# A change to a kernel

A Trainium2 kernel in raw Bass. Each change is traced through the code before it is run; then its result is given, and at the end why.

## The inputs

From the reference program:

~~~python
D_MODEL = 1024
BATCH = 1
SEQ = 2048
DEPTH = 2
CHUNK = 64
N_MIXERS = 2
N_ATTN_LAYERS = (DEPTH + 1) // 2
N_RNN_LAYERS = DEPTH // 2
ATTN_HEADS = 16
ATTN_HEAD_DIM = D_MODEL // ATTN_HEADS
ATTN_WIDTH = ATTN_HEADS * ATTN_HEAD_DIM
Q_BLOCK = 128
RNN_WIDTH = D_MODEL
RNN_BLOCK_WIDTH = 256
RNN_BLOCKS = RNN_WIDTH // RNN_BLOCK_WIDTH
CONV_WIDTH = 4
LRU_C = 8.0
DEEPNORM_ALPHA = (2.0 * DEPTH) ** 0.25
DEEPNORM_BETA = (8.0 * DEPTH) ** -0.25
LN_EPS = 1e-5
kernel_name = "fox_rglru_deepnorm_hybrid"
_drawn_inputs = setup_inputs
def setup_inputs(seed: int = 0) -> dict:
    key = jax.random.key(seed)
    ks = jax.random.split(key, 16)
    nA, nR = N_ATTN_LAYERS, N_RNN_LAYERS
    f32 = jnp.float32
    x = jax.random.normal(ks[0], (BATCH, SEQ, D_MODEL), f32)
    ln_g = 1.0 + 0.02 * jax.random.normal(ks[1], (DEPTH, D_MODEL), f32)
    ln_b = 0.02 * jax.random.normal(ks[2], (DEPTH, D_MODEL), f32)
    attn_w_in = jax.random.normal(ks[3], (nA, D_MODEL, 4 * ATTN_WIDTH + ATTN_HEADS), f32) * D_MODEL ** -0.5
    attn_b_f = jax.random.uniform(ks[4], (nA, ATTN_HEADS), f32, 1.0, 4.0)
    attn_w_out = jax.random.normal(ks[5], (nA, ATTN_WIDTH, D_MODEL), f32) * (ATTN_WIDTH ** -0.5 * DEEPNORM_BETA)
    rnn_w_in = jax.random.normal(ks[6], (nR, D_MODEL, 2 * RNN_WIDTH), f32) * D_MODEL ** -0.5
    rnn_conv_w = jax.random.normal(ks[7], (nR, CONV_WIDTH, RNN_WIDTH), f32) * CONV_WIDTH ** -0.5
    rnn_conv_b = 0.02 * jax.random.normal(ks[8], (nR, RNN_WIDTH), f32)
    rnn_w_a = jax.random.normal(ks[9], (nR, RNN_BLOCKS, RNN_BLOCK_WIDTH, RNN_BLOCK_WIDTH), f32) * RNN_BLOCK_WIDTH ** -0.5
    rnn_b_a = 0.02 * jax.random.normal(ks[10], (nR, RNN_WIDTH), f32)
    rnn_w_i = jax.random.normal(ks[11], (nR, RNN_BLOCKS, RNN_BLOCK_WIDTH, RNN_BLOCK_WIDTH), f32) * RNN_BLOCK_WIDTH ** -0.5
    rnn_b_i = 0.02 * jax.random.normal(ks[12], (nR, RNN_WIDTH), f32)
    a0 = jax.random.uniform(ks[13], (nR, RNN_WIDTH), f32, 0.9, 0.999)
    rnn_lambda = jnp.log(a0) - jnp.log1p(-a0)
    rnn_w_out = jax.random.normal(ks[14], (nR, RNN_WIDTH, D_MODEL), f32) * (RNN_WIDTH ** -0.5 * DEEPNORM_BETA)
    return {
        "x": x, "ln_g": ln_g, "ln_b": ln_b,
        "attn_w_in": attn_w_in, "attn_b_f": attn_b_f, "attn_w_out": attn_w_out,
        "rnn_w_in": rnn_w_in, "rnn_conv_w": rnn_conv_w, "rnn_conv_b": rnn_conv_b,
        "rnn_w_a": rnn_w_a, "rnn_b_a": rnn_b_a, "rnn_w_i": rnn_w_i, "rnn_b_i": rnn_b_i,
        "rnn_lambda": rnn_lambda, "rnn_w_out": rnn_w_out,
    }
def setup_inputs(seed=0):
    import zlib
    import numpy as np
    out = dict(_drawn_inputs(seed))
    spreads = {}
    factors = {'rnn_conv_b': 5.87, 'rnn_b_a': 64.0, 'rnn_b_i': 55.859}
    for name, (base, spread) in spreads.items():
        noise = np.random.default_rng([zlib.crc32(name.encode()), seed]).standard_normal(out[name].shape)
        drawn = base * np.exp(spread * noise) if base else spread * noise
        out[name] = __import__('jax').numpy.asarray(drawn.astype(out[name].dtype))
    for name, factor in factors.items():
        out[name] = (out[name] * factor).astype(out[name].dtype)
    return out
~~~

## The kernel

This version passes the check below. Parts that the changes do not touch are left out, as marked.

~~~python
import itertools
from contextlib import ExitStack
import concourse.bass as bass
from concourse import mybir
P = 128
BANK = 512
ALU = mybir.AluOpType
ACT = mybir.ActivationFunctionType
F32 = mybir.dt.float32
F32R = mybir.dt.float32r
BF16 = mybir.dt.bfloat16
AX_X = mybir.AxisListType.X
HEADS = 16
HEAD_DIM = 64
CONV_WIDTH = 4
# ... lines 16 to 29 left out
def raw(ap):
    return ap.bitcast(F32)
HELD = {}
def project(nc, stage, x, w, groups, gate_bias=None, cum=None):
# ... lines 34 to 60 left out
    with ExitStack() as ctx:
# ... lines 62 to 92 left out
        def slot(t):
            if t < 4:
                return raw(stg[:, t, :, :]).rearrange("p a b -> p (a b)")
# ... lines 96 to 104 left out
        def _(sp):
# ... lines 106 to 117 left out
            def store(t):
# ... lines 119 to 125 left out
                if kind == "split":
                    sp.dma_start(dst[:, j * STRIP + m * P:j * STRIP + (m + 1) * P, c * BANK:(c + 1) * BANK]
                                 .rearrange("t p s -> p t s"), raw(stg[:, s, :, :])).then_inc(stored[s], 16)
                elif kind == "rows":
                    hs = STRIP // HEAD_DIM
                    out = dst[q * 2 * P:(q + 1) * 2 * P, j * hs:(j + 1) * hs, :]
                    sp.dma_start(out.rearrange("(t p) h e -> p t (h e)", t=2),
                                 raw(stg[:, s, :, :])).then_inc(stored[s], 16)
                else:
                    sp.dma_start(dst[j * STRIP + m * P:j * STRIP + (m + 1) * P, c * BANK:(c + 1) * BANK],
                                 raw(stg[:, s, 0, :])).then_inc(stored[s], 16)
# ... lines 137 to 163 left out
        def _(pool):
# ... lines 165 to 168 left out
            nc.gpsimd.memset(raw(wf[:, :, :, :]), 0.0).then_inc(f_zero, 1)
# ... lines 170 to 240 left out
        def _(act):
# ... lines 242 to 246 left out
            def evacuate(t):
                kind, _, _, _, g = strips[place(t)[0]]
                func = ACT.Silu if kind == "silu" else ACT.Copy
                scale = -HEAD_DIM ** -0.5 if kind == "split" and g == 0 else 1.0
# ... lines 251 to 253 left out
                out = halves(kind, s)[0] if split_in(kind) else raw(stg[:, s, 0, :])
                nc.scalar.activation(out, source(kind, s), func, scale=scale).then_inc(evac_h, 1)
            def softplus(n):
# ... lines 257 to 267 left out
                nc.scalar.activation(fe, fe, ACT.Exp, scale=-1.0).then_inc(f_act, 1)
# ... lines 269 to 286 left out
        def _(dve):
            def low(t):
                for b in range(2):
                    dve.wait_ge(high_out, 2 * t + b + 1)
                    at = (slice(None), slice(4 * b, 4 * b + 4), slice(t * P, (t + 1) * P))
                    nc.vector.tensor_tensor(xl[at], tps[(2 * t + b) % 4][:, :, :], raw(xh[at]), ALU.subtract)\
                        .then_inc(low_out, 1)
            def split(strip, m, loads):
# ... lines 295 to 302 left out
                nc.vector.tensor_tensor(wl[:, u, :, cols], wst[:, :, cols], raw(wh[:, u, :, cols]), ALU.subtract)\
                    .then_inc(w_split, 1)
            def take_low(t):
# ... lines 306 to 308 left out
                scale = -HEAD_DIM ** -0.5 if kind == "split" and g == 0 else 1.0
# ... lines 310 to 312 left out
                if scale != 1.0:
                    nc.vector.scalar_tensor_tensor(out=lo, in0=source(kind, s), scalar=scale, in1=raw(hi),
                                                   op0=ALU.mult, op1=ALU.subtract).then_inc(evac_l, 1)
                else:
                    nc.vector.tensor_tensor(lo, source(kind, s), raw(hi), ALU.subtract).then_inc(evac_l, 1)
            def split_forget():
# ... lines 319 to 322 left out
                nc.vector.tensor_tensor(wf[:, 1, :, 0:HEADS], wfs[:, :, :], raw(wf[:, 0, :, 0:HEADS]), ALU.subtract)\
                    .then_inc(f_split, 1)
            def forget_sums(n):
                dve.wait_ge(f_act, 3 * n + 3)
                nc.vector.scalar_tensor_tensor(out=fe, in0=fz[n], scalar=0.0, in1=fe, op0=ALU.min,
                                               op1=ALU.subtract).then_inc(f_dve, 1)
# ... lines 329 to 336 left out
                nc.vector.tensor_scalar(f_out[n][2].bitcast(F32R), fcum, -1.0, None, ALU.mult).then_inc(f_dve, 1)
                dve.wait_ge(f_dve, 6 * n + 5)
                nc.vector.tensor_tensor(f_out[n][1], fcum, f_out[n][0], ALU.subtract).then_inc(f_dve, 1)
                dve.wait_ge(f_dve, 6 * n + 6)
                nc.vector.tensor_scalar(f_out[n][3], f_out[n][1], -1.0, None, ALU.mult).then_inc(f_dve, 1)
# ... lines 342 to 371 left out
def attend(nc, stage, qs, ks, vs, gs, cum, ys):
# ... lines 373 to 375 left out
    GT = QT // 2
    GW = 2 * P
    STEPS = 2 * QT
    GROUPS = 2 * GT
    PAIRS = D // HEAD_DIM // 2
# ... lines 381 to 388 left out
    HG = GT // 2
    LAG = 4
    AR = LAG + 2
    ALL = GROUPS * PAIRS
# ... lines 393 to 397 left out
    with ExitStack() as ctx:
# ... lines 399 to 407 left out
        gate = a.sb("gate", [HEAD_DIM, 4, GW])
        low_sum = a.sb("low_sum", [HEAD_DIM, 2, GW])
        scale = a.sb("scale", [HEAD_DIM, 2, HG, GW])
        att = a.sb("att", [HEAD_DIM, AR, GW])
        y = a.sb("y", [HEAD_DIM, GW])
        yh = a.sb("yh", [HEAD_DIM, 2, GW], F32R)
        yl = a.sb("yl", [HEAD_DIM, 2, GW], F32R)
        least = a.sb("least", [P, ROWS, PB])
        den = a.sb("den", [P, 2, 2 * HG])
        rden = a.sb("rden", [P, 2, 2 * HG])
        rden_rows = a.sb("rden_rows", [2 * HG, 2, P])
# ... lines 419 to 424 left out
        inverse_sums = nc.dram_tensor("inverse_sums", (2, HG * GW), F32, kind="Internal").ap()
# ... lines 426 to 432 left out
        gate_loaded = [a.sem(f"gate_loaded{i}") for i in range(4)]
        y_stored = [a.sem(f"y_stored{i}") for i in range(2)]
# ... lines 435 to 445 left out
        scale_loaded = [a.sem(f"scale_loaded{i}") for i in range(2)]
        moved = a.sem("moved")
        summed = a.sem("summed")
        scaled = a.sem("scaled")
        gated = a.sem("gated")
        y_ready = a.sem("y_ready")
        block = ctx.enter_context(nc.Block())
        @block.sync
        def _(sp):
            def head_rows(h):
                return slice(h * HEAD_DIM, (h + 1) * HEAD_DIM) if isinstance(h, int) else bass.ds(h * HEAD_DIM, HEAD_DIM)
            def load_first_head():
                lo, hi, A = slice(0, HEAD_DIM), slice(HEAD_DIM, P), HEAD_DIM
                for c in range(S // BANK):
                    at = slice(c * BANK, (c + 1) * BANK)
                    for dst, src in ((q1[0][lo, at], qs[0, lo, at]), (k1[0][lo, at], ks[0, lo, at]),
                                     (q1[0][hi, at], qs[0, lo, at]), (k1[0][hi, at], ks[1, lo, at]),
                                     (q2[0][lo, at], qs[1, lo, at]), (k2[0][lo, at], ks[0, lo, at])):
                        sp.dma_start(raw(dst), src).then_inc(first_rows[c], 16)
                    if c == 0:
                        sp.wait_ge(ones_ready, 2)
                    for dst, k in ((q2[0][A + 2:A + 4, at], 2), (k2[0][A:A + 2, at], 0)):
                        sp.dma_start(raw(dst), cum[k:k + 2, 0:1, at].rearrange("k h s -> (k h) s"))\
                            .then_inc(first_rows[c], 16)
                    sp.dma_start(raw(val[0][:, c * PB:(c + 1) * PB, :]),
                                 vs[at, 0:1, :].rearrange("(t p) h e -> p t (h e)", p=P)).then_inc(first_val[c], 16)
                    if c == 0:
                        load_gate(0)
                        load_gate(1)
            def load_head(it, hp):
                h = 2 * it + hp
                rows = head_rows(h)
                one = bass.ds(h, 1) if not isinstance(h, int) else slice(h, h + 1)
                wait(sp, scored, chunks_before(it, QT * (hp + 1)) - CH if hp == 0 else it * CH)
                wait(sp, weighed, it * GROUPS - GT if hp == 0 else it * GROUPS)
                sp.sem_inc(waited, 1)
                lo, hi = slice(0, HEAD_DIM), slice(HEAD_DIM, P)
                A = HEAD_DIM
                for n, (dst, src) in enumerate(((q1[hp][lo, :], qs[0, rows, :]), (q1[hp][hi, :], qs[0, rows, :]),
                                 (k1[hp][lo, :], ks[0, rows, :]), (k1[hp][hi, :], ks[1, rows, :]),
                                 (q2[hp][lo, :], qs[1, rows, :]), (k2[hp][lo, :], ks[0, rows, :]),
                                 (q2[hp][A + 2:A + 4, :], cum[2:4, one, :].rearrange("k h s -> (k h) s")),
                                 (k2[hp][A:A + 2, :], cum[0:2, one, :].rearrange("k h s -> (k h) s")))):
                    if n == 6 and hp and isinstance(it, int) and it == 0:
                        sp.wait_ge(ones_ready, 4)
                    sp.dma_start(raw(dst), src).then_inc(head_loaded[hp], 16)
                sp.dma_start(raw(val[hp][:, :, :]), vs[:, one, :].rearrange("(t p) h e -> p t (h e)", p=P))\
                    .then_inc(val_loaded[hp], 16)
            def load_gate(n):
                h, c = n // GT, n % GT * GW
                wait(sp, gated, 2 * (n - 3))
                sp.dma_start(gate[:, n % 4, :], gs[head_rows(h), c:c + GW]).then_inc(gate_loaded[n % 4], 16)
            def load_scale(f):
                sp.wait_ge(rden_out, f + 1)
                sp.dma_start(inverse_sums[f % 2].rearrange("(e p) -> e p", p=P), rden_rows[:, f % 2, :])\
                    .then_inc(rden_stored, 16)
                wait(sp, gated, 2 * HG * (f - 1))
                sp.wait_ge(rden_stored, 16 * (f + 1))
                sp.dma_start(scale[:, f % 2, :, :].rearrange("p g s -> p (g s)"),
                             inverse_sums[f % 2].partition_broadcast(HEAD_DIM)).then_inc(scale_loaded[f % 2], 16)
            def store_y(n):
                h, c = n // GT, n % GT * GW
                sp.wait_ge(y_ready, n + 1)
                for l, t in enumerate((yh, yl)):
                    sp.dma_start(ys[l, head_rows(h), c:c + GW], raw(t[:, n % 2, :])).then_inc(y_stored[n % 2], 16)
            load_first_head()
            load_head(0, 1)
            for n in range(ALL):
                if n + 2 < ALL:
                    load_gate(n + 2)
                if n == 0:
                    load_scale(0)
                if n % HG == HG - 1 and n + 1 < ALL:
                    load_scale(n // HG + 1)
                store_y(n)
                ahead = n + LAG + 1
                if ahead % GROUPS == 0 and ahead < ALL:
                    load_head(ahead // GROUPS, 1)
                if ahead % GROUPS == GT and ahead // GROUPS + 1 < PAIRS:
                    load_head(ahead // GROUPS + 1, 0)
            for i in range(2):
                sp.wait_ge(y_stored[i], 16 * GROUPS * PAIRS)
        @block.gpsimd
        def _(pool):
            for t in (ident, identb, mask):
                nc.gpsimd.memset(t[:, :], 0.0).then_inc(const_ready, 1)
            pool.wait_ge(const_ready, 3)
            for t in (ident, identb):
                nc.gpsimd.affine_select(out=t[:, :], in_=t[:, :], compare_op=ALU.not_equal, fill=1.0, base=0,
                                        pattern=[[-1, P]], channel_multiplier=1).then_inc(const_ready, 1)
            nc.gpsimd.affine_select(out=mask[:, :], in_=mask[:, :], compare_op=ALU.is_ge, fill=MASKED, base=0,
                                    pattern=[[-1, P]], channel_multiplier=1).then_inc(const_ready, 1)
            def add_halves(n):
                pool.wait_ge(moved, 2 * n + 2)
                nc.gpsimd.tensor_tensor(att[:, n % AR, :], att[:, n % AR, :], low_sum[:, n % 2, :], ALU.add)\
                    .then_inc(summed, 1)
            def finish(n):
                b, f = n % 2, n // HG
                pool.wait_ge(gate_loaded[n % 4], 16 * (n // 4 + 1))
                pool.wait_ge(scale_loaded[f % 2], 16 * (f // 2 + 1))
                nc.gpsimd.tensor_tensor(gate[:, n % 4, :], scale[:, f % 2, n % HG, :], gate[:, n % 4, :], ALU.mult)\
                    .then_inc(scaled, 1)
                wait(pool, y_stored[b], 32 * (n // 2))
                wait(pool, scaled, n + 1)
                wait(pool, summed, n + 1)
                wait(pool, y_ready, n)
                nc.gpsimd.tensor_tensor(yh[:, b, :], att[:, n % AR, :], gate[:, n % 4, :], ALU.mult).then_inc(gated, 1)
# ... lines 553 to 561 stand in the diff
        def _(pe):
            pe.wait_ge(const_ready, 6)
            def score(it, s, j):
                hp, i = s // QT, s % QT
                if isinstance(it, int) and it == 0 and hp == 0:
                    if i % PB == 0 and j == 0:
                        pe.wait_ge(first_rows[i // PB], 128)
                elif i == 0 and j == 0:
                    wait(pe, head_loaded[hp], 128 * (it + hp))
                c = first[s] + j
                w = width(s, j)
                out = sps[c % SB][:, 0:w]
                wait(pe, scores_out, it * CH + c - SB + 1)
                keys = slice(j * BANK, j * BANK + w)
                last = j == n_chunks[s] - 1
                K = HEAD_DIM + 4
                nc.tensor.matmul(out, q1[hp][:, i * P:(i + 1) * P], k1[hp][:, keys], start=True, stop=False)
                mm = nc.tensor.matmul(out, q2[hp][0:K, i * P:(i + 1) * P], k2[hp][0:K, keys], start=False,
                                      stop=not last)
                if last:
                    mm = nc.tensor.matmul(sps[c % SB][:, w - P:w], identb[:, :], mask[:, :], start=False, stop=True)
                mm.then_inc(scored, 1)
            def turn(it, s, j):
                if j == 0:
                    wait(pe, probs_ready, it * STEPS + s + 1)
                c = first[s] + j
                wait(pe, low_out, it * CH + c - TB + 1)
                for k in range(width(s, j) // P):
                    t0 = (j * PB + k) * P
                    mm = nc.tensor.transpose(tps[c % TB][:, k, :], probs[s % ROWS][:, t0:t0 + P], ident[:, :])
                mm.then_inc(turned, 1)
            def weigh(it, g, lo, hi):
                hp, gh, b = g // GT, g % GT, g % 2
                KT = 2 * gh + 2
                if lo == 0:
                    if isinstance(it, int) and it == 0 and hp == 0:
                        if gh % 2 == 0:
                            pe.wait_ge(first_val[gh // 2], 16)
                    elif gh == 0:
                        wait(pe, val_loaded[hp], 16 * (it + hp))
                    wait(pe, low_out, it * CH + first[2 * g + 1] + n_chunks[2 * g + 1])
                    wait(pe, moved, 2 * (it * GROUPS + g - 1))
                    if g % HG == 0:
                        wait(pe, rden_out, (it * GROUPS + g) // HG)
                for kt in range(lo, hi):
                    c0 = P if kt == KT - 1 else 0
                    for t in (ph, pl):
                        mm = nc.tensor.matmul(ops[b][:, 0, c0:GW], val[hp][:, kt, :], t[b][:, kt, c0:GW],
                                              start=(kt == 0 and t is ph), stop=(kt == KT - 1 and t is pl))
                if hi == KT:
                    mm.then_inc(weighed, 1)
                    if g % HG == HG - 2:
                        f = (it * GROUPS + g) // HG
                        wait(pe, rden_ready, f + 1)
                        nc.tensor.transpose(ops[b][0:2 * HG, 1, 0:P], rden[:, f % 2, :], ident[:, :]).then_inc(rden_turned, 1)
            def step(it, s, begun):
                t_it, t_s = (it, s - TURN_LAG) if s >= TURN_LAG else (it - 1, s - TURN_LAG + STEPS)
                g = (s - TURN_LAG - 2) // 2
                w_it, w_g = (it, g) if g >= 0 else (it - 1, g + GROUPS)
                turning = (s >= TURN_LAG or begun) and t_s < STEPS
                weighing = (g >= 0 or begun) and w_g < GROUPS
                KT = 2 * (w_g % GT) + 2
                lo, hi = (0, KT // 2) if (s - TURN_LAG) % 2 == 0 else (KT // 2, KT)
                scoring = s < STEPS
                scores_now = n_chunks[s] if scoring else 0
                parts = max(scores_now + (n_chunks[t_s] if turning else 0), 1)
                turns = n_chunks[t_s] if turning else 0
                order = alternate(scores_now, turns, -1)
                for j in range(parts):
                    if order and order[j][0]:
                        turn(t_it, t_s, order[j][1])
                    elif order:
                        score(it, s, order[j][1])
                    if weighing:
                        k0, k1_ = (lo + (hi - lo) * max(j + d - SKIP, 0) // max(parts - SKIP, 1) for d in range(2))
                        if j + 1 == parts:
                            k1_ = hi
                        if k1_ > k0:
                            weigh(w_it, w_g, k0, k1_)
            for s in range(STEPS):
                step(0, s, False)
            for it in range(1, PAIRS):
                for s in range(STEPS):
                    step(it, s, True)
            for s in range(STEPS, STEPS + 2 + TURN_LAG):
                step(PAIRS - 1, s, True)
        @block.scalar
        def _(act):
            def exps(it, s):
                i, g = s % QT, s // 2
                w = (i + 1) * P
                wait(act, scores_out, it * CH + first[s] + n_chunks[s])
                f = (it * GROUPS + g) // HG
                wait(act, rden_ready, f - 1)
                nc.scalar.activation(probs[s % ROWS][:, 0:w], probs[s % ROWS][:, 0:w], ACT.Exp,
                                     bias=least[:, s % ROWS, n_chunks[s] - 1:n_chunks[s]], scale=-1.0,
                                     accum_out=den[:, f % 2, s % (2 * HG):s % (2 * HG) + 1]).then_inc(probs_ready, 1)
            def high(it, s, j):
                i, g = s % QT, s // 2
                if j == 0:
                    wait(act, weighed, it * GROUPS + g - 1)
                c, n = first[s] + j, width(s, j) // P
                wait(act, turned, it * CH + c + 1)
                nc.scalar.activation(ph[g % 2][:, j * PB:j * PB + n, i % 2 * P:(i % 2 + 1) * P],
                                     tps[c % TB][:, 0:n, :], ACT.Copy).then_inc(high_out, 1)
            def move(it, g):
                n, b = it * GROUPS + g, g % 2
                act.wait_ge(weighed, n + 1)
                if n % HG == HG - 2:
                    f = n // HG
                    act.wait_ge(rden_turned, f + 1)
                    wait(act, rden_stored, 16 * (f - 1))
                    nc.scalar.activation(rden_rows[:, f % 2, :], ops[b][0:2 * HG, 1, 0:P], ACT.Copy).then_inc(rden_out, 1)
                wait(act, summed, n - 1)
                wait(act, gated, 2 * (n - AR + 1))
                nc.scalar.activation(att[:, n % AR, :], ops[b][0:HEAD_DIM, 0, :], ACT.Copy).then_inc(moved, 1)
                nc.scalar.activation(low_sum[:, b, :], ops[b][HEAD_DIM:P, 0, :], ACT.Copy).then_inc(moved, 1)
            def step(it, s, begun):
                def at(d, run):
                    n = s - d
                    if n >= 0 and n < STEPS:
                        run(it, n)
                    elif n < 0 and begun:
                        run(it - 1, n + STEPS)
                at(TURN_LAG, lambda t, n: [high(t, n, j) for j in range(n_chunks[n])])
                at(1, exps)
                if (s - TURN_LAG) % 2 == 0:
                    at(TURN_LAG + 3, lambda t, n: move(t, n // 2))
            for s in range(STEPS):
                step(0, s, False)
            for it in range(1, PAIRS):
                for s in range(STEPS):
                    step(it, s, True)
            for s in range(STEPS, STEPS + 3 + TURN_LAG):
                step(PAIRS - 1, s, False)
        @block.vector
        def _(dve):
            for hp in range(2):
                for t in (q2[hp], k2[hp]):
                    nc.vector.memset(raw(t[HEAD_DIM:HEAD_DIM + 4, :]), 1.0).then_inc(ones_ready, 1)
            def take(it, s, j):
                if j == 0:
                    wait(dve, turned, chunks_before(it, s - ROWS + 1))
                c, w = first[s] + j, width(s, j)
                wait(dve, scored, it * CH + c + 1)
                if j:
                    wait(dve, scores_out, it * CH + c)
                nc.vector.tensor_scalar(probs[s % ROWS][:, j * BANK:j * BANK + w], sps[c % SB][:, 0:w], 1.0,
                                        least[:, s % ROWS, j - 1:j] if j else None, ALU.mult, ALU.min,
                                        accum_out=least[:, s % ROWS, j:j + 1]).then_inc(scores_out, 1)
            def low(it, s, j):
                i, g = s % QT, s // 2
                c, n = first[s] + j, width(s, j) // P
                wait(dve, high_out, it * CH + c + 1)
                at = (slice(None), slice(j * PB, j * PB + n), slice(i % 2 * P, (i % 2 + 1) * P))
                nc.vector.tensor_tensor(pl[g % 2][at], tps[c % TB][:, 0:n, :], raw(ph[g % 2][at]), ALU.subtract)\
                    .then_inc(low_out, 1)
            def invert(it, g):
                f = (it * GROUPS + g) // HG
                if g % HG == HG - 1:
# ... lines 722 to 727 stand in the diff
                    if n >= 0 and n < STEPS:
                        run(it, n)
                    elif n < 0 and begun:
                        run(it - 1, n + STEPS)
                t_it, t_s = (it, s - TURN_LAG) if s >= TURN_LAG else (it - 1, s - TURN_LAG + STEPS)
                turning = (s >= TURN_LAG or begun) and t_s < STEPS
                scores_now = n_chunks[s] if s < STEPS else 0
                turns = n_chunks[t_s] if turning else 0
                for k, (second, j) in enumerate(alternate(scores_now, turns, 1)):
                    if k == 1 and s % 2 == 1:
                        at(2, lambda t, n: invert(t, n // 2))
                    if second:
                        low(t_it, t_s, j)
                    else:
                        take(it, s, j)
            for s in range(STEPS):
                step(0, s, False)
            for it in range(1, PAIRS):
                for s in range(STEPS):
# ... lines 747 to 752 stand in the diff
    w_in = HELD.pop("w_in")
    ys0, w_out0, x0, ln_g0, ln_b0 = HELD.pop("merge")
    S, D = x1.shape
    ys1 = nc.dram_tensor("y_gated", (2, D, S), F32, kind="Internal").ap()
    KC, ST = D // P, S // P
    NC = S // BANK
    BLOCKS = w_a.shape[0]
    CT = 2
    STEPS = BLOCKS * NC
    STRIPS = 4 * BLOCKS
    TILES = STRIPS * NC
    RING = 4
    HALO = CONV_WIDTH - 1
    NPAR = CONV_WIDTH + 4
    KT = D // P
    EARLY = 2 * NC
    LATE = TILES - 2 * NC
    DH = D // BANK
    YW = 2 * P
    WP = 4
    CP = KC // WP
    KEPT = ST // 2
    w_v = w_in.rearrange("(c p) f -> p c f", p=P)
    u_v = us.rearrange("(t p) s -> p t s", p=P)
    g_v = gs.rearrange("(t p) s -> p t s", p=P)
    y_v = ys1.rearrange("l (t p) s -> l p t s", p=P)
    m_y = [y.rearrange("l (c p) s -> p l c s", p=P) for y in (ys0, ys1)]
    m_w = [w.rearrange("(c p) d -> p c d", p=P) for w in (w_out0, w_out)]
    m_x, m_out = (x0, x1), (x1, out)
    m_ln = ((ln_g0, ln_b0), (ln_g, ln_b))
    turns_after = {4: (0,), 5: (1, 2), 6: (3,), 7: (4,), 8: (5,), 9: (6,), 10: (7,)}
    turns_early = {0: (8, 9), 1: (10, 11), 2: (12,), 3: (13, 14), 4: (15,)}
    def place(t):
        if t < EARLY:
            return t % 2, t // 2
        if t >= LATE:
            return STRIPS - 2 + t % 2, (t - LATE) // 2
        return t // NC, t % NC
    def last_tile(strip):
        return EARLY - 2 + strip if strip < 2 else (TILES - 2 + strip % 2 if strip >= STRIPS - 2 else NC * strip + NC - 1)
    def row_tile(strip):
        return strip // 4 * 2 + strip % 2
    def is_gate(strip):
        return strip % 4 >= 2
    def tile_of(strip, c):
        if strip < 2:
            return 2 * c + strip
        return LATE + 2 * c + strip % 2 if strip >= STRIPS - 2 else NC * strip + c
    def chunk_done(c):
        return LATE + 2 * c + 2
    def step_tiles(n):
        if n < STEPS - 4:
            t = NC * (n + 2)
            return (range(t, t + NC), ()) if n < STEPS - 5 else ((t, t + 1), (t + 2, t + 3))
        t = LATE + 2 * (n - STEPS + 4)
        return (t, t + 1), ()
    def load_of(strip):
        return strip + (strip + 1) // 4
    def gate_load_of(j):
        return 5 * j + 3
    with ExitStack() as ctx:
        a = Alloc(nc, ctx, stage)
        xh = a.sb("xh", [P, NC, KC, BANK], F32R)
        with ExitStack() as overlay:
            xl_raw = Alloc(nc, overlay, stage).sb("xl_raw", [P, NC, KC, BANK])
        xl = a.sb("xl", [P, NC, KC, BANK], F32R)
        wst = a.sb("wst", [P, KC, P])
        with ExitStack() as overlay:
            o = Alloc(nc, overlay, stage)
            wh = o.sb("wh", [P, 2, KC, P], F32R)
            wl = o.sb("wl", [P, 2, KC, P], F32R)
        xt1 = a.sb("xt1", [P, RING, D])
        with ExitStack() as overlay:
            o = Alloc(nc, overlay, stage)
            gwh = o.sb("gwh", [P, 2, CT, CT * P], F32R)
            gwl = o.sb("gwl", [P, 2, CT, CT * P], F32R)
        gain = a.sb("gain", [P, D])
        shift = a.sb("shift", [P, D])
        work = a.sb("work", [P, 4, D])
        with ExitStack() as overlay:
# ... lines 833 to 839 left out
        gate = a.sb("gate", [P, CT, BANK])
# ... lines 841 to 855 left out
        yl, yh = a_.bitcast(F32R), q_.bitcast(F32R)
# ... lines 857 to 881 left out
        p_loaded, m_high, m_split, m_products, summed, stat, rooted_rows, inverted, normed, gained, shifted = (
            a.sem(n) for n in ("p_loaded", "m_high", "m_split", "m_products", "summed", "stat", "rooted_rows", "inverted",
# ... lines 884 to 890 left out
        y_stored = a.sem("y_stored")
# ... lines 892 to 918 left out
        gated = a.sem("gated")
# ... lines 920 to 932 left out
        def _(sp):
            def load_y(r, j):
                if r == 0 and j >= 6:
                    sp.wait_ge(m_products, 2 * (j - 2) + 2)
                if r == 1:
                    sp.wait_ge(y_stored, 32 * (STEPS - NC + j // 2 + 1))
# ... lines 939 to 942 left out
                sp.dma_start(raw(m_rows(r, j)), m_y[r][:, :, :, j * YW:(j + 1) * YW]).then_inc(y_loaded[j % 4], 16)
# ... lines 944 to 980 left out
            def load_gate(n):
                wait(sp, y_split, 2 * n)
                stored_through(sp, tile_of(n // NC * 4 + 3, n % NC))
                sp.dma_start(gate[:, :, :], g_v[:, features(n), positions(n)]).then_inc(g_loaded, 16)
            def store_y(n):
                for k, y in enumerate((yh, yl)):
                    sp.wait_ge(y_split, 2 * n + 1 + k)
                    sp.dma_start(y_v[k, :, features(n), positions(n)], raw(y)).then_inc(y_stored, 16)
            for h in range(WP):
# ... lines 990 to 992 left out
                for c in range(h * CP, (h + 1) * CP):
                    for j in range(2):
                        sp.dma_start(raw(m_rows(0, j)[:, :, c, :]), m_y[0][:, :, c, j * YW:(j + 1) * YW])\
# ... lines 996 to 1076 left out
        def _(pool):
            def scale_rows(r, n):
                m = ST * r + n
                pool.wait_ge(normed, m + 1)
                nc.gpsimd.tensor_tensor(residual(r, n), residual(r, n), gain[:, :], ALU.mult).then_inc(gained, 1)
# ... lines 1082 to 1098 left out
        def _(pe):
# ... lines 1100 to 1106 left out
            def merge_tile(r, n):
                j = n // 2
                pe.wait_ge(y_loaded[j % 4], 16 * (j // 4 + (1 if r or j % 4 >= 2 else 0) + (r * (1 if j % 4 < 2 else 2))))
                if r == 0:
                    pe.wait_ge(summed, (n - 4 if n < 6 else n - 2) + 1)
# ... lines 1112 to 1114 left out
                else:
                    pe.wait_ge(summed, ST + n - 1)
# ... lines 1117 to 1133 left out
            def project_tile(t):
# ... lines 1135 to 1137 left out
                if t < RING:
                    pe.wait_ge(summed, ST - 1 + t // 2)
# ... lines 1140 to 1167 left out
            for n in range(RING, ST):
                merge_tile(0, n)
                if n == RING:
                    pe.wait_ge(rows_loaded, 80)
                    pe.wait_ge(summed, RING)
# ... lines 1173 to 1196 left out
        def _(act):
# ... lines 1198 to 1214 left out
            def tap(n):
# ... lines 1216 to 1218 left out
                for t in range(CT):
                    nc.scalar.activation(uc[n % 2][:, t, :], u[:, t, HALO:], ACT.Identity, bias=column(par[:, CB, :], n, t),
                                         scale=column(par[:, CONV_WIDTH - 1, :], n, t)).then_inc(tapped, 1)
            def nonlinear(n):
# ... lines 1223 to 1228 left out
                wait(act, gated, n)
# ... lines 1230 to 1234 left out
                wait(act, y_stored, 32 * n)
                for t in range(CT):
                    nc.scalar.activation(a_[:, t, :], r_[:, t, :], ACT.Exp, scale=column(ndecay, n, t)).then_inc(decayed, 1)
                act.wait_ge(decayed, 2 * CT * n + CT)
                for t in range(CT):
                    nc.scalar.activation(r_[:, t, :], r_[:, t, :], ACT.Tanh, scale=column(decay, n, t)).then_inc(decayed, 1)
# ... lines 1241 to 1246 left out
            for n in range(ST):
                if n == RING + 1:
# ... lines 1249 to 1251 left out
                    nc.scalar.activation(tiny[:, T_EXP, :], tiny[:, T_ABS, :], ACT.Exp, scale=-1.0).then_inc(par_act, 1)
# ... lines 1253 to 1285 left out
        def _(dve):
# ... lines 1287 to 1292 left out
            def weights_low(r, c):
                dve.wait_ge(m_high, KC * r + c + 1)
                nc.vector.tensor_tensor(m_block(r, xl, c), m_block(r, xl_raw, c), raw(m_block(r, xh, c)), ALU.subtract)\
                    .then_inc(m_split, 1)
            def add_rows(r, n):
# ... lines 1298 to 1301 left out
                nc.vector.scalar_tensor_tensor(out=row, in0=row, scalar=ALPHA, in1=m_psum(r, n)[:, :, :],
                                               op0=ALU.mult, op1=ALU.add).then_inc(summed, 1)
                dve.wait_ge(summed, m + 1)
# ... lines 1305 to 1311 left out
            def norm_rows(r, n):
# ... lines 1313 to 1316 left out
                nc.vector.tensor_scalar(residual(r, n), residual(r, n), mean_var[:, b, 0:1], rstd[:, b, 1:2],
                                        ALU.subtract, ALU.mult).then_inc(normed, 1)
            def low(t):
                for b in range(2):
                    dve.wait_ge(high_out, 2 * t + b + 1)
                    at = (slice(None), t // 4, slice(4 * b, 4 * b + 4), slice(t % 4 * P, (t % 4 + 1) * P))
                    nc.vector.tensor_tensor(xl[at], tps((2 * t + b) % 4), raw(xh[at]), ALU.subtract).then_inc(low_out, 1)
            def split(load, hi, lo, landed):
# ... lines 1325 to 1327 left out
                nc.vector.tensor_tensor(lo, wst[:, :, :].rearrange("p c f -> p (c f)"), raw(hi), ALU.subtract)\
# ... lines 1329 to 1338 left out
            def convolve(n):
                for k in range(HALO):
                    for t in range(CT):
# ... lines 1342 to 1347 left out
                        nc.vector.scalar_tensor_tensor(out=uc[n % 2][:, t, :], in0=u[:, t, k:k + BANK],
                                                       scalar=column(par[:, k, :], n, t), in1=uc[n % 2][:, t, :],
                                                       op0=ALU.mult, op1=ALU.add).then_inc(convolved, 1)
            def split_u(n):
# ... lines 1352 to 1355 left out
                nc.vector.tensor_tensor(ul[:, :, :], uc[n % 2][:, :, :], raw(uh[:, :, :]), ALU.subtract).then_inc(u_split, 1)
            def feed(n):
                dve.wait_ge(sig, 2 * CT * (n + 1))
                nc.vector.tensor_tensor(i_, i_, uc[n % 2][:, :, :], ALU.mult).then_inc(inputs, 1)
            def remainder(n):
                dve.wait_ge(squared, n + 1)
                dve.wait_ge(decayed, 2 * CT * (n + 1))
                nc.vector.scalar_tensor_tensor(out=r_, in0=q_, scalar=1.0, in1=r_, op0=ALU.add, op1=ALU.mult)\
                    .then_inc(rest, 1)
            def scan(n):
                dve.wait_ge(rooted, n + 1)
                dve.wait_ge(inputs, n + 1)
                nc.vector.tensor_tensor(i_, i_, r_, ALU.mult).then_inc(fed, 1)
# ... lines 1369 to 1371 left out
                for t in range(CT):
                    nc.vector.tensor_tensor_scan(i_[:, t, :], a_[:, t, :], i_[:, t, :], carry[:, t:t + 1] if n % NC else 0.0,
                                                 ALU.mult, ALU.add).then_inc(scanned, 1)
# ... lines 1375 to 1377 left out
                nc.vector.tensor_tensor(gate[:, :, :], gate[:, :, :], i_, ALU.mult).then_inc(gated, 1)
                dve.wait_ge(gated, n + 1)
                nc.vector.tensor_copy(yh, gate[:, :, :]).then_inc(y_split, 1)
                dve.wait_ge(y_split, 2 * n + 1)
                nc.vector.tensor_tensor(yl, gate[:, :, :], raw(yh), ALU.subtract).then_inc(y_split, 1)
            def parameters():
# ... lines 1384 to 1389 left out
                own(nc.vector.tensor_tensor(T(T_REC), T(T_REC), T(T_SAME), ALU.mult))
                own(nc.vector.tensor_tensor(T(T_REC), T(T_REC), T(T_EXP), ALU.mult))
                own(nc.vector.tensor_scalar(T(T_SP), par[:, LAM, :], -1.0, 0.0, ALU.mult, ALU.max))
                own(nc.vector.tensor_tensor(T(T_SP), T(T_SP), T(T_REC), ALU.add))
                nc.vector.tensor_scalar(decay[:, :], T(T_SP), LRU_C, None, ALU.mult).then_inc(decay_ready, 1)
                nc.vector.tensor_scalar(ndecay[:, :], T(T_SP), -LRU_C, None, ALU.mult).then_inc(decay_ready, 1)
# ... lines 1396 to 1483 left out
~~~

## The check

Each version is built for the chip and then run in the instruction-level simulator with its race detector on. The run must end, and the outputs must be finite and agree with the reference within bounds. A version can fail by a data race, a semaphore race, a deadlock, NaN or inf, wrong values, a read of memory that it has not written, or a refusal by the build. The simulator fills memory that was never written with NaN and refuses most reads of bytes that still belong to an earlier tile.

## Change 1, to the kernel above

~~~diff
--- before.py
+++ after.py
@@ -553,9 +553,8 @@
                 nc.gpsimd.tensor_tensor(y[:, :], att[:, n % AR, :], gate[:, n % 4, :], ALU.mult).then_inc(gated, 1)
                 wait(pool, gated, 2 * n + 2)
                 nc.gpsimd.tensor_tensor(yl[:, b, :], y[:, :], raw(yh[:, b, :]), ALU.subtract).then_inc(y_ready, 1)
-            for n in range(ALL + LAG):
-                if n < ALL:
-                    add_halves(n)
+            for n in range(ALL):
+                add_halves(n)
                 if n >= LAG:
                     finish(n - LAG)
         @block.tensor
@@ -722,6 +721,20 @@
                     wait(dve, probs_ready, it * STEPS + 2 * g + 2)
                     wait(dve, rden_turned, f - 1)
                     nc.vector.reciprocal(rden[:, f % 2, :], den[:, f % 2, :]).then_inc(rden_ready, 1)
+            def finish(n):
+                b, f = n % 2, n // HG
+                dve.wait_ge(gate_loaded[n % 4], 16 * (n // 4 + 1))
+                dve.wait_ge(scale_loaded[f % 2], 16 * (f // 2 + 1))
+                nc.vector.tensor_tensor(gate[:, n % 4, :], scale[:, f % 2, n % HG, :], gate[:, n % 4, :], ALU.mult)\
+                    .then_inc(scaled, 1)
+                dve.wait_ge(y_stored[b], 32 * (n // 2))
+                dve.wait_ge(scaled, n + 1)
+                dve.wait_ge(summed, n + 1)
+                dve.wait_ge(y_ready, n)
+                nc.vector.tensor_tensor(yh[:, b, :], att[:, n % AR, :], gate[:, n % 4, :], ALU.mult).then_inc(gated, 1)
+                nc.vector.tensor_tensor(y[:, :], att[:, n % AR, :], gate[:, n % 4, :], ALU.mult).then_inc(gated, 1)
+                dve.wait_ge(gated, 2 * n + 2)
+                nc.vector.tensor_tensor(yl[:, b, :], y[:, :], raw(yh[:, b, :]), ALU.subtract).then_inc(y_ready, 1)
             def step(it, s, begun):
                 def at(d, run):
                     n = s - d
@@ -747,6 +760,8 @@
                     step(it, s, True)
             for s in range(STEPS, STEPS + 3 + TURN_LAG):
                 step(PAIRS - 1, s, False)
+            for n in range(ALL - LAG, ALL):
+                finish(n)
 def merge(nc, stage, ys, w_out, x, ln_g, ln_b, out):
     HELD["merge"] = (ys, w_out, x, ln_g, ln_b)
 def recur(nc, stage, us, gs, conv_w, conv_b, w_a, b_a, w_i, b_i, lam, w_out, x1, ln_g, ln_b, out):
~~~

### Trace

1. The diff, hunk by hunk.
- Hunk 1 (Pool loop): the range falls from `ALL + LAG` to `ALL`. `add_halves` still runs for every n, while `finish` on Pool now stops at ALL-LAG-1.
- Hunk 2 (Vector): a new `finish(n)` uses `gate`, `scale`, `att`, `y`, `yh`, `yl`. It waits on `gate_loaded`, `scale_loaded`, `y_stored`, `scaled`, `summed`, `y_ready` and `gated`, and increments `scaled`, `gated` and `y_ready`.
- Hunk 3 (Vector tail): `finish(n)` for n in ALL-LAG..ALL-1, after the drain steps.

2. Constants. S = 2048, and QT = S/128 = 16 follows from `load_head`'s use of `QT` row tiles. So GT = 8, GROUPS = 16, HG = 4, PAIRS = 1024/64/2 = 8, ALL = 128, LAG = 4 and AR = 6. Pool finishes 0..123 and Vector finishes 124..127. Pool's trip n = 4 does `add_halves(4)`, `finish(0)`. Trip 64 does `add_halves(64)`, `finish(60)`. Trip 127 does `add_halves(127)`, `finish(123)`. Each n is finished exactly once.

3. Operand legality. `gate`, `scale`, `att`, `y`, `yh` and `yl` are SBUF tiles whose partition extent is HEAD_DIM = 64, all starting at the same partition of their tensors. The width GW is 256 and the operands are fp32 or float32r. The Vector engine adds, multiplies and subtracts two tensors, and no operand is in PSUM. The outputs `yh` and `yl` stay F32R with the fp32 view `raw(yh...)` read back, as on Pool. No new tile is allocated, so space is unchanged. This closes.

4. Can the tail deadlock? Vector enters `finish(124)` after its last `low` and `invert`, so PE's last `weigh` is not held by the new code. `summed >= 125` comes from Pool's `add_halves(124)`. `y_ready >= 124` comes from Pool's `finish(123)`, which follows `add_halves(127)` and its `moved >= 256`. Scalar's `move(127)` waits `gated >= 2*(127-6+1) = 244`, which is Pool's `finish(121)`, and `summed >= 126`. Pool reaches both on trips 125 and 126. No cycle appears.

5. Gates and scales for the tail. `load_gate(124)` waits `gated >= 242`, and `load_gate(127)` waits `gated >= 248`, which is the last total Pool can give (124 * 2). SP issues `load_gate(127)` at n = 125, after `store_y(124)`, which needs `y_ready >= 125` from Vector's `finish(124)`. That Vector call needs gate 124, already loaded. `load_gate(126)` is issued at SP's n = 124, before `store_y(124)`, and waits `gated >= 246`, which Pool supplies. No circular wait exists here.

6. Data of the tail. `y` has a single slot: Pool's `finish(123)` reads it for `yl` and increments `y_ready` to 124. Vector writes `y` only after `y_ready >= 124`. `yh[:, 0]` for n = 124 waits `y_stored[0] >= 32*62 = 1984`, which covers the 62 even stores 0..122. `att` slot 124 % 6 = 4 is covered by `summed >= 125`. Within Vector, `finish(125)` overwrites `y` after `y_ready >= 125`, so the earlier `yl` has completed. `gated >= 2n+2` covers both products. These close.

7. Next, `scaled`. It used to have one incrementing engine, Pool. Pool's `finish(123)` issues its gate product, `.then_inc(scaled, 1)`, then `wait(pool, scaled, n + 1)`, that is `scaled >= 124`. Vector's `finish(124)` issues its own gate product with `.then_inc(scaled, 1)`, before any wait on `scaled`, `summed` or `y_ready`. Is Vector's increment held until Pool's product for 123 is complete and waited for?

8. The two waits ahead of it are tested.
- `gate_loaded[0] >= 16*32 = 512`: the 32nd load into slot 0 is `load_gate(124)`, issued at SP's n = 122. It waits `gated >= 242`, and `store_y(121)` before it waited `y_ready >= 122`. That proves finishes 0..121 only.
- `scale_loaded[1] >= 16*16 = 256`: this is `load_scale(31)`, issued at SP's n = 123 ahead of `store_y(123)`. It waits `rden_out >= 32`, set in `move(126)`, then `gated >= 2*4*30 = 240`, and `rden_stored`. SP has by then passed `store_y(122)`, so `y_ready >= 123`: finishes 0..122 are proved complete.
Neither names `finish(123)`.

9. Does Vector's earlier program supply the missing order? Its last `low` waits `high_out`, and its last `invert` waits `probs_ready` and `rden_turned`. All of these can be met without Pool's trip 127. That trip starts with `moved >= 256`, needing `weigh(127)`, which itself follows Vector's last `low`. So Vector can stand at `finish(124)` while Pool still waits in `add_halves(127)`.

10. The values. After `finish(122)`, `scaled` = 123. If Vector's product for 124 completes first, `scaled` = 124. Pool then issues its product for 123 on `gate[:, 3, :]`, and its wait for 124 is already met by Vector's increment. The Trainium skill, in the GPSIMD Engine Reference, states that consecutive Pool instructions are not a barrier and that completion gates only what waits on the semaphore. The wait thus no longer proves Pool's own product landed. Pool's `yh` and `y` products may read `gate[:, 3, :]` unproved, a dependent hazard of the same fault.

11. Timing. `load_scale(31)` has two dependent DMAs after `y_ready >= 123`, so Pool's product for 123 will often land first and the values will often be right. The increment and the wait stay unordered all the same.

12. The other shared semaphores. `gated` and `y_ready` are incremented by Vector only after `y_ready >= 124`, beyond every Pool increment and every Pool wait on them. SP's waits on them at 248 and below are met by Pool alone. Within Vector, `scaled >= 125` needs all 124 Pool increments plus its own, which is sound. Only Pool's `scaled >= 124` is ambiguous.

13. Weighing. Space, operands, progress and buffer reuse hold. The fault is Vector's first `scaled` increment, unordered with Pool's wait for 124, on any schedule where order is judged by semaphores. The data hazard on gate slot 3 is secondary and depends on timing. The forecast is a semaphore race on `scaled`.

Verdict before the run: it fails with a semaphore race (chance of passing: 6 in 100).

### Result

The version failed with a semaphore race.

~~~text
SemaphoreRace: DVE (I-22809) increments semaphore 167:at_scaled from 124 to 125 and is not ordered after Pool (I-8558)'s wait for it >= 124, which can be met by Pool (I-8554) (incremented it to 124) and also by this update: on hardware the wait may pass after either.
~~~

## Trying a fix

Steps 7 to 10 found it: Vector's `finish(124)` raises `scaled` from 124 to 125 unordered with Pool's `finish(123)` wait for 124. The repair can put the product behind that wait; `y_ready >= 124`, already waited for, does so but stands too late.

~~~diff
--- before.py
+++ after.py
@@ -724,4 +724,5 @@
             def finish(n):
                 b, f = n % 2, n // HG
+                dve.wait_ge(y_ready, n)
                 dve.wait_ge(gate_loaded[n % 4], 16 * (n // 4 + 1))
                 dve.wait_ge(scale_loaded[f % 2], 16 * (f // 2 + 1))
@@ -731,5 +732,4 @@
                 dve.wait_ge(scaled, n + 1)
                 dve.wait_ge(summed, n + 1)
-                dve.wait_ge(y_ready, n)
                 nc.vector.tensor_tensor(yh[:, b, :], att[:, n % AR, :], gate[:, n % 4, :], ALU.mult).then_inc(gated, 1)
                 nc.vector.tensor_tensor(y[:, :], att[:, n % AR, :], gate[:, n % 4, :], ALU.mult).then_inc(gated, 1)
~~~

Pool raises `y_ready` to 124 only after its wait for `scaled >= 124`, so Vector's increment now follows both. No count changes, and the wait only moves earlier in the same call; Pool's `finish(123)` needs nothing from Vector's tail, so no cycle arises. `gated` and `y_ready` keep their order behind the same wait. The remaining risk is a second race that the first report hid, which the printed lines do not show. Chance of passing: 93 in 100.

The patched version passed the check.

The run bears out the cause and the moved wait; the patched version was not run on a chip. The patch cures the fault: Vector's product for 124 now follows Pool's wait. It gives up the overlap of that product with Pool's `finish(123)`, and for 125 to 127 puts each gate product behind Vector's own preceding `yl`. A semaphore of its own for Vector's gate products, with Vector's wait counted on it, should also serve; that was not run.

## Why change 1 failed

The message reports a breach of this rule: a wait must not be meetable by an increment from another engine that the wait does not count and that is ordered neither after the wait nor after the increments it counted. In the kernel before the change only Pool incremented `scaled`, in the order in which it waited for it.

On a chip the wait can pass early. Whether data suffers is unclear: the gate product and its readers cover the same 64 partitions, and the GPSIMD page of the Trainium skill describes stale reads only across cores. Wrong values were not run.

The trace in hindsight. Steps 7 to 9 decided it, and they hold. Step 4 is false in "Pool reaches both on trips 125 and 126": `gated >= 244` comes from `finish(121)` and `summed >= 126` from `add_halves(125)`, both in trip 125. Step 10 leans on the barrier warning, which concerns partitions written by a different core; it does not establish the hazard on `gate[:, 3, :]`, which the results leave open. Step 2 rests on the left-out definition of QT, and step 3 on left-out allocation for the shared start partition. Step 12 is false where it has SP's waits on both semaphores at 248 and below met by Pool alone: that is true of `gated`, but SP's waits for `y_ready` at 125 to 128 are met by Vector's `finish(124)` to `finish(127)`. Its finding that `gated` and `y_ready` are sound behind `y_ready >= 124` stands, and the pass of the patched version agrees with it.

To carry over. When the last calls of a loop move to another engine and keep incrementing the same semaphore, check every wait that the new engine's increments could help to meet: each such increment that the wait does not count must be ordered after the wait, or after the increments that the wait counts.
